# A change to a kernel

A Trainium2 kernel in Tile for eight cores. Each change is traced through the code before it is run; then its result is given, and at the end why.

## The inputs

From the reference program:

~~~python
D_MODEL = 1024
BATCH = 1
SEQ = 1024
DEPTH = 2
CHUNK = 64
N_AB = (DEPTH + 1) // 2
N_C = DEPTH // 2
RMS_EPS = 1e-6
RG_WIDTH = D_MODEL
RG_BLOCKS = 16
RG_BLOCK = RG_WIDTH // RG_BLOCKS
RG_CONV = 4
RG_C = 8.0
HG_HEADS = 8
HG_DK = D_MODEL // HG_HEADS
HG_DV = D_MODEL // HG_HEADS
HG_KW = HG_HEADS * HG_DK
HG_VW = HG_HEADS * HG_DV
AB_SPLITS = (RG_WIDTH, RG_WIDTH, HG_KW, HG_KW, HG_VW, HG_VW)
AB_IN = sum(AB_SPLITS)
AB_OUT = RG_WIDTH + HG_VW
RW_HEAD = 64
RW_HEADS = D_MODEL // RW_HEAD
RW_WIDTH = RW_HEADS * RW_HEAD
RW_DECAY_LORA = 64
RW_AAA_LORA = 64
RW_GN_EPS = 64e-5
kernel_name = "hybrid_rglru_hgrn2_rwkv7_trunk"
_first_inputs = setup_float32
_narrow_inputs = setup_float32
~~~

The reference program's inputs, by name, type and shape, before any split over the cores:

~~~text
x: bfloat16 [1, 1024, 1024]
pre_norm: bfloat16 [2, 1024]
post_norm: bfloat16 [2, 1024]
ab_w_in: bfloat16 [1, 1024, 6144]
ab_w_out: bfloat16 [1, 2048, 1024]
rg_conv_w: bfloat16 [1, 4, 1024]
rg_conv_b: bfloat16 [1, 1024]
rg_w_a: bfloat16 [1, 16, 64, 64]
rg_b_a: bfloat16 [1, 1024]
rg_w_x: bfloat16 [1, 16, 64, 64]
rg_b_x: bfloat16 [1, 1024]
rg_lambda: bfloat16 [1, 1024]
hg_lower_bounds: bfloat16 [3, 1024]
hg_out_norm: bfloat16 [1, 128]
rw_mu: bfloat16 [1, 6, 1024]
rw_w_in: bfloat16 [1, 4, 1024, 1024]
rw_w_out: bfloat16 [1, 1024, 1024]
rw_w0: bfloat16 [1, 1024]
rw_w1: bfloat16 [1, 1024, 64]
rw_w2: bfloat16 [1, 64, 1024]
rw_a0: bfloat16 [1, 1024]
rw_a1: bfloat16 [1, 1024, 64]
rw_a2: bfloat16 [1, 64, 1024]
rw_k_k: bfloat16 [1, 1024]
rw_k_a: bfloat16 [1, 1024]
rw_r_k: bfloat16 [1, 16, 64]
rw_ln_w: bfloat16 [1, 1024]
rw_ln_b: bfloat16 [1, 1024]
~~~

## The kernel

This version passes the check below. Parts that the changes do not touch are left out, as marked.

~~~python
import math
from contextlib import ExitStack
import numpy as np
import concourse.bass as bass
from concourse import mybir
from concourse.libnrt import PhysicalAddress, get_dma_mask_from_physical, logical_to_physical_core_id
CORES = ("core_a", "core_b", "hbm")
BF = mybir.dt.bfloat16
F32 = mybir.dt.float32
AF = mybir.ActivationFunctionType
OP = mybir.AluOpType
AX = mybir.AxisListType
RG = [list(range(8))]
LN_HALF = math.log(0.5)
DECAY = math.exp(-0.5)
def input_shard_spec():
    ch = CORES
    return {
        "x": (None, ch, None),
        "rg_conv_w": (None, None, ch), "rg_conv_b": (None, ch), "rg_b_a": (None, ch),
        "rg_b_x": (None, ch), "rg_lambda": (None, ch), "hg_lower_bounds": (None, ch),
        "rw_w0": (None, ch), "rw_a0": (None, ch), "rw_k_k": (None, ch), "rw_k_a": (None, ch),
        "rw_ln_w": (None, ch), "rw_ln_b": (None, ch), "rg_w_a": (None, ch, None, None),
        "rg_w_x": (None, ch, None, None), "rw_r_k": (None, ch, None),
        "rw_w2": (None, None, ch), "rw_a2": (None, None, ch),
    }
# ... lines 27 to 44 left out
DBG = None
def phys_of(arm, logical):
    return PhysicalAddress.from_phys(logical_to_physical_core_id(logical, arm.node_id_4, trn_type="TRN2"), node_id=arm.node_id_4)
def send_mask(arm, src, dst):
    return get_dma_mask_from_physical(*(logical_to_physical_core_id(c, arm.node_id_4, trn_type="TRN2") for c in (src, dst)))
def kernel(tc, ins, outs):
# ... lines 51 to 62 left out
    with st:
        P = st.enter_context(tc.sbuf_pool(name="persist", bufs=1))
        st.enter_context(stp)
        st.enter_context(stb)
        st.enter_context(st1)
        st.enter_context(st2)
        PS = stp.enter_context(tc.psum_pool(name="ps", bufs=1))
        WB = stb.enter_context(tc.sbuf_pool(name="weights", bufs=1))
        W = st1.enter_context(tc.sbuf_pool(name="work1", bufs=1, side="right"))
        cnt = [0]
        def T(pool, shape, dt, tag, bufs=1):
            cnt[0] += 1
            return pool.tile(shape, dt, name=f"{tag}_{cnt[0]}", tag=tag, bufs=bufs)
        def PJ():
            return T(PS, [128, 2, 512], F32, "pj", 2)
        def MM(dt=F32):
            return T(PS, [128, 512 if dt == F32 else 1024], dt, "mm", 4)
        def FT(n=1024):
            return T(W, [128, n], F32, "F", 5)
        def BT(n=1024):
            return T(W, [128, n], BF, "B", 9)
        def flat(ps):
            return ps[:].rearrange("p h f -> p (h f)")
        def v3(t, j=128):
            return t[:].rearrange("p (c j) -> p c j", j=j)
        def fl(t):
            return t[:].rearrange("p a b -> p (a b)")
        def dump(ap):
            t = T(P, [128, 1024], BF, "dump", 1)
            ve.tensor_copy(out=t[:], in_=ap)
            sy.dma_start(out=outs[0][0, 128 * ndump[0]:128 * ndump[0] + 128, :], in_=t[:])
            ndump[0] += 1
        EX = {n: T(P, [128, 8, 128], BF, "ex_" + n) for n in ("hr", "orr", "hid", "k", "r", "v", "g", "y")}
        EX["halo"] = T(P, [8, 1024], BF, "ex_halo")
        xT = T(WB, [128, 4, 8, 2, 128], BF, "big0")
        stc = ExitStack()
        st.enter_context(stc)
        cc = stc.enter_context(tc.collective(replica_groups=RG, shared_outs=[t[:] for t in EX.values()] + [xT[:]], sems=len(EX) + 4))
        sem_of = dict(zip(EX, cc.sems))
        def exchange(nm, src, **pat):
            dst = EX[nm]
            n = cc.remote_dma_broadcast_einops(dst[:], src, remote_sem=sem_of[nm], **pat)
            cc.wait_inc(sem_of[nm], n, acquire=[dst[:]])
            return dst
        def gather_x(j, src):
            sem = cc.sems[len(EX) + j]
            n = cc.remote_dma_broadcast_einops(xT[:, j], src, remote_sem=sem, repeat="R p k f -> S p R k f")
            cc.wait_inc(sem, n, acquire=[xT[:, j]])
        def a2a(nm, src):
            return exchange(nm, src[:], rearrange="R p S f -> S p R f")
        sync_dep = mybir.DependencyInfo(mybir.DependencyClass.Sync, mybir.DependencyReason.DATA)
        nosync_dep = mybir.DependencyInfo(mybir.DependencyClass.NoSync, mybir.DependencyReason.DATA)
        paced = []
        def paced_load(dst, src, n):
            k = 8 // n
            for q in range(n):
                d = sy.dma_start(out=dst[:, k * q:k * q + k, :], in_=src[:, k * q:k * q + k, :])
                if len(paced) > 1:
                    tc.add_manual_dep(d.ins, paced[-2].ins.name, sync_dep, reason="bounded prefetch")
                paced.append(d)
        x0 = T(P, [128, 1024], BF, "x0")
        sy.dma_start(out=x0[:], in_=ins["x"][0])
        C = T(P, [128, C_END], BF, "C")
# ... lines 126 to 129 left out
        def load_w(s):
            src = ins["ab_w_in"][0][:, bass.ds(pid * 128 + 1024 * s, 128)].rearrange("(k p) n -> p k n", p=128)
            return sy.dma_start(out=wi[:, :, s, :], in_=src)
# ... lines 133 to 139 left out
        def small(c0, n, src, t=spb):
            sy.dma_start(out=t[:, c0:c0 + n], in_=src)
# ... lines 142 to 185 left out
        def load_wr(m, tag):
            wr[m] = T(WB, [128, 8, 1024], BF, tag)
            paced_load(wr[m], ins["rw_w_in"][0, m].rearrange("(k p) d -> p k d", p=128), 4)
# ... lines 189 to 192 left out
        def col(c):
            return sp[:, c:c + 1]
# ... lines 195 to 200 left out
        def D1(c):
            return sc[:, c:c + 1]
# ... lines 203 to 210 left out
        man = ExitStack()
        st.enter_context(man)
        man.enter_context(tc.manual_schedule(engines={mybir.EngineType.Activation}))
        def lnexp():
            ac.preload_act_table_set("natural_log_exp_and_others")
        def silutanh():
            ac.preload_act_table_set("silu_and_others")
# ... lines 218 to 235 left out
        tc.add_manual_dep(late.ins, last.ins.name, sync_dep, reason="x first")
# ... lines 237 to 266 left out
        def proj_part(ps, sec, ks):
            for k in ks:
                for h in range(2):
                    pe.matmul(ps[:, h, :], lhsT=wi[:, k, sec, :], rhs=xT[:, k // 2, 4 * h:4 * h + 4, k % 2, :], start=(k == 0), stop=(k == 7))
        manpe = ExitStack()
        st.enter_context(manpe)
        manpe.enter_context(tc.manual_schedule(engines={mybir.EngineType.PE}))
        ps_f, ps_q = PJ(), PJ()
        proj_part(ps_f, 3, range(0, 2))
# ... lines 276 to 282 left out
        H = [slice(0, 512), slice(512, 1024)]
# ... lines 284 to 301 left out
        def split_exp(Gv, n, j):
            d = FT()
            dv = d[:].rearrange("p (c e j) -> p c e j", e=2, j=j)
            ref = Gv[:, :, 0, j - 1:j].to_broadcast([128, n, j])
            po.tensor_tensor(out=dv[:, :, 0, :], in0=ref, in1=Gv[:, :, 0, :], op=OP.subtract)
            po.tensor_tensor(out=dv[:, :, 1, :], in0=Gv[:, :, 1, :], in1=ref, op=OP.subtract)
            e = BT()
            ac.activation(out=e[:], in_=d[:], func=AF.Exp)
            return e
        def kq(e, j):
            o = BT()
            ov, ev = (t[:].rearrange("p (c e j) -> p c e j", e=2, j=j) for t in (o, e))
            kv, qv = (t[:].rearrange("p (c e j) -> p c e j", e=2, j=j) for t in (k1, qs))
            ve.tensor_tensor(out=ov[:, :, 0, :], in0=ev[:, :, 0, :], in1=kv[:, :, 0, :], op=OP.mult)
            ve.tensor_tensor(out=ov[:, :, 1, :], in0=ev[:, :, 1, :], in1=qv[:, :, 1, :], op=OP.mult)
            return o
# ... lines 318 to 339 left out
        KT = T(W, [128, 8, 128], BF, "KT")
# ... lines 341 to 362 left out
        V = T(W, [128, 8, 128], BF, "V")
# ... lines 364 to 390 left out
        U = T(W, [128, 8, 128], BF, "U")
        for g in range(2):
# ... lines 393 to 397 left out
            for t in ts:
                if t == 0:
                    ve.tensor_copy(out=U[:, 0, :], in_=zs[t])
                else:
                    lastu = ve.scalar_tensor_tensor(out=U[:, t, :], in0=U[:, t - 1, :], scalar=aend[:, t:t + 1], in1=zs[t], op0=OP.mult, op1=OP.add)
        hgm = C[:, C_HG:C_HG + 128].unsqueeze(1).to_broadcast([128, 4, 128])
# ... lines 404 to 417 left out
        tc.add_manual_dep(hsc.ins, lastu.ins.name, nosync_dep, reason="state chain first")
# ... lines 419 to 423 left out
        H = [slice(0, 512), slice(512, 1024)]
# ... lines 425 to 451 left out
        X = st2.enter_context(tc.sbuf_pool(name="work2", bufs=1, reuse_waits="tile", side="right"))
# ... lines 453 to 463 left out
        def F2(n=1024):
            return T(X, [128, n], F32, "F2", 1)
        def B2(n=1024):
            return T(X, [128, n], BF, "B2", 16)
# ... lines 468 to 476 left out
        for h in range(2):
            for k in range(8):
                pe.matmul(pm[h][:], lhsT=hr[:, k, :], rhs=wo[0][:, k, 512 * h:512 * h + 512], start=(k == 0), stop=False)
        for h in range(2):
            for k in range(8):
                pe.matmul(pm[h][:], lhsT=orr[:, k, :], rhs=wo[1][:, k, 512 * h:512 * h + 512], start=False, stop=(k == 7))
        wro = T(P, [128, 8, 1024], BF, "big2")
        paced_load(wro, ins["rw_w_out"][0].rearrange("(k p) d -> p k d", p=128), 4)
        H = [slice(0, 512), slice(512, 1024)]
        def rms2(srcs, c0):
            for h in range(2):
                jk = B2()
                ac.activation(out=jk[:, H[h]], in_=srcs[h], func=AF.Square, accum_out=D1(c0 + h))
            ve.tensor_tensor(out=D1(c0 + 2), in0=D1(c0), in1=D1(c0 + 1), op=OP.add)
            ac.activation(out=D1(c0 + 2), in_=D1(c0 + 2), func=AF.Ln, scale=1.0 / 1024, bias=D1(eps6))
            ac.activation(out=D1(c0 + 2), in_=D1(c0 + 2), func=AF.Exp, scale=-0.5)
            return D1(c0 + 2)
        pmw = F2()
        for h in range(2):
            ve.tensor_tensor(out=pmw[:, H[h]], in0=pm[h][:], in1=rows[:, 0, H[h]], op=OP.mult)
        r1 = rms2([pm[0][:], pm[1][:]], 32)
        x1 = T(P, [128, 1024], F32, "x1")
        x1w = B2()
        u1 = T(X, [128, 1024], BF, "u1")
        for h in range(2):
            ve.scalar_tensor_tensor(out=x1[:, H[h]], in0=pmw[:, H[h]], scalar=r1, in1=x0[:, H[h]], op0=OP.mult, op1=OP.add)
        ve.tensor_tensor(out=x1w[:, H[0]], in0=x1[:, H[0]], in1=rows[:, 1, H[0]], op=OP.mult)
        r2 = rms2([x1[:, H[0]], x1[:, H[1]]], 36)
        po.tensor_tensor(out=x1w[:, H[1]], in0=x1[:, H[1]], in1=rows[:, 1, H[1]], op=OP.mult)
        ve.tensor_scalar(out=u1[:], in0=x1w[:], scalar1=r2, scalar2=None, op0=OP.mult)
        hrow = exchange("halo", u1[127:128, :], repeat="R p f -> S (R p) f")
        pd, pu = [MM(), MM()], [MM(), MM()]
        dmat = C[:, C_D:C_D + 128]
        uT, dT = T(X, [128, 1024], BF, "uT"), T(X, [128, 1024], BF, "dT")
        for rhs, pp, dst, eng in ((dmat, pd, dT, ve), (ident, pu, uT, ac)):
            for h in range(2):
                for k in range(4):
                    pe.matmul(pp[h][:, 128 * k:128 * k + 128], lhsT=u1[:, 512 * h + 128 * k:512 * h + 128 * k + 128], rhs=rhs, start=(k == 0), stop=(k == 3))
                if eng is ac:
                    ac.activation(out=dst[:, H[h]], in_=pp[h][:], func=AF.Copy)
                else:
                    ve.tensor_copy(out=dst[:, H[h]], in_=pp[h][:])
        def mix(m, eng):
            t = B2()
            eng.tensor_tensor(out=t[:], in0=dT[:], in1=mu[:, m].rearrange("p a b -> p (a b)"), op=OP.mult)
            eng.tensor_tensor(out=t[:], in0=t[:], in1=uT[:], op=OP.add)
            c0 = v3(t)[:, :, 0]
            eng.tensor_tensor(out=c0, in0=c0, in1=fix[:, m, :], op=OP.add)
            return t
        silutanh()
        ph = MM()
        for k in range(8):
            pe.matmul(ph[:, 0:128], lhsT=wl[:, k, :], rhs=uT[:, 128 * k:128 * k + 128], start=(k == 0), stop=False)
        for k in range(8):
            pe.matmul(ph[:, 0:128], lhsT=wlm[:, k, :], rhs=dT[:, 128 * k:128 * k + 128], start=False, stop=False)
        phal = MM()
        for k in range(8):
            pe.matmul(phal[:, k:k + 1], lhsT=hrow[:, 128 * k:128 * k + 128], rhs=hal[:], start=True, stop=True)
        hcol = T(X, [128, 8], BF, "hcol")
        fix = T(X, [128, 4, 8], F32, "fix")
        ve.tensor_copy(out=hcol[:], in_=phal[:, 0:8])
        ve.tensor_tensor(out=fix[:], in0=muc[:, 0:4, :], in1=phal[:, 0:8].unsqueeze(1).to_broadcast([128, 4, 8]), op=OP.mult)
        for k in range(8):
            pe.matmul(ph[:, 0:1], lhsT=wlm[:, k, :], rhs=hcol[:, k:k + 1], start=False, stop=(k == 7))
        hid = T(X, [128, 128], BF, "hidt")
        ac.activation(out=hid[0:64, :], in_=ph[0:64, 0:128], func=AF.Tanh)
        ac.activation(out=hid[64:128, :], in_=ph[64:128, 0:128], func=AF.Copy)
        hf = fl(exchange("hid", hid[:], repeat="R p f -> S p R f"))
        mixes = {m: mix(m, ve) for m in (1, 3, 0, 2)}
        def send(nm, src):
            return cc.remote_dma_broadcast_einops(EX[nm][:], src[:], remote_sem=sem_of[nm], rearrange="R p S f -> S p R f")
        def recv(nm, n):
            cc.wait_inc(sem_of[nm], n, acquire=[EX[nm][:]])
            return EX[nm]
        def snd():
            return T(X, [128, 8, 128], BF, "snd", 2)
        def proj_piece(m, pp, s_):
            o = slice(128 * (s_ % 4), 128 * (s_ % 4) + 128)
            for k in range(8):
                pe.matmul(pp[s_ // 4][:, o], lhsT=wr[m][:, k, 128 * s_:128 * s_ + 128], rhs=mixes[m][:, 128 * k:128 * k + 128],
                          start=(k == 0 and s_ % 4 == 0), stop=(k == 7 and s_ % 4 == 3))
        def proj_half(m, pp, h):
            for k in range(8):
                pe.matmul(pp[:], lhsT=mixes[m][:, 128 * k:128 * k + 128], rhs=wr[m][:, k, 512 * h:512 * h + 512], start=(k == 0), stop=(k == 7))
        mandv = ExitStack()
        st.enter_context(mandv)
        mandv.enter_context(tc.manual_schedule(engines={mybir.EngineType.DVE}))
        pj = PJ()
        pk = [pj[:, 0, :], pj[:, 1, :]]
        sk = snd()
        for s_ in range(6):
            proj_piece(1, pk, s_)
        ac.activation(out=fl(sk)[:, H[0]], in_=pk[0], func=AF.Copy)
        thz = T(X, [128, 8, 129], F32, "thz")
        po.memset(thz[:, :, 0:1], 0.0)
        tha = B2()
        for h in range(2):
            pz = MM()
            pe.matmul(pz[:], lhsT=w2[0:64, :], rhs=hf[0:64, H[h]], start=True, stop=True)
            ac.activation(out=thz[:, 4 * h:4 * h + 4, 1:129], in_=pz[:].rearrange("p (c t) -> p c t", t=128), func=AF.Tanh, scale=0.5, bias=D1(14))
        pas = [MM(), MM()]
        for h in range(2):
            pe.matmul(pas[h][:], lhsT=w2[64:128, :], rhs=hf[64:128, H[h]], start=True, stop=True)
        for s_ in range(6, 8):
            proj_piece(1, pk, s_)
        ac.activation(out=fl(sk)[:, H[1]], in_=pk[1], func=AF.Copy)
        nk = send("k", sk)
        for h in range(2):
            ac.activation(out=tha[:, H[h]], in_=pas[h][:], func=AF.Tanh, scale=0.5, bias=D1(15))
        lnexp()
        Rc = T(X, [128, 8, 129], F32, "Rc")
        ac2 = T(X, [128, 2, 8], F32, "ac2")
        alr = T(X, [128, 8], F32, "alr")
        kp, hb, ksq, rn, kk = B2(), B2(), B2(), F2(), B2()
        def dscan(h):
            t4 = slice(4 * h, 4 * h + 4)
            ve.tensor_scalar(out=thz[:, t4, 1:129], in0=thz[:, t4, 1:129], scalar1=1.0, scalar2=None, op0=OP.add)
            ve.tensor_tensor_scan(out=fl(Rc)[:, 516 * h:516 * h + 516], data0=rm129[:, 516 * h:516 * h + 516],
                                  data1=fl(thz)[:, 516 * h:516 * h + 516], initial=0.0, op0=OP.mult, op1=OP.add)
        def dcentre(h):
            t4 = slice(4 * h, 4 * h + 4)
            ve.tensor_copy(out=ac2[:, 0, t4], in_=Rc[:, t4, 64])
            ve.tensor_tensor(out=Rc[:, t4], in0=Rc[:, t4], in1=ac2[:, 0, t4].unsqueeze(2).to_broadcast([128, 4, 129]), op=OP.subtract)
        dscan(0)
        dcentre(0)
        ve.tensor_scalar(out=kp[:], in0=tha[:], scalar1=D1(16), scalar2=D1(17), op0=OP.mult, op1=OP.add)
        dscan(1)
        ve.tensor_scalar(out=hb[:], in0=tha[:], scalar1=0.5, scalar2=0.5, op0=OP.mult, op1=OP.add)
        sg = snd()
        pg = [MM(), MM()]
        for h in range(2):
            proj_half(3, pg[h], h)
        rck = recv("k", nk)
        kr = fl(rck)
        for h in range(2):
            ve.tensor_tensor(out=ksq[:, H[h]], in0=kr[:, H[h]], in1=kr[:, H[h]], op=OP.mult)
            po.tensor_tensor(out=kp[:, H[h]], in0=kp[:, H[h]], in1=kr[:, H[h]], op=OP.mult)
        dcentre(1)
        pns = [MM(), MM()]
        for h in range(2):
            pe.matmul(pns[h][:], lhsT=blkk[:], rhs=ksq[:, H[h]], start=True, stop=True)
            ve.tensor_scalar(out=rn[:, H[h]], in0=pns[h][:], scalar1=1e-24, scalar2=None, op0=OP.max)
        EA, ER, EI = B2(), B2(), B2()
        def ei(h):
            t4 = slice(4 * h, 4 * h + 4)
            ac.activation(out=v3(EI)[:, t4], in_=Rc[:, t4, 1:129], func=AF.Exp, scale=0.5 * DECAY)
        def ea(h):
            t4 = slice(4 * h, 4 * h + 4)
            ac.activation(out=v3(EA)[:, t4], in_=Rc[:, t4, 0:128], func=AF.Exp, scale=-0.5 * DECAY)
        def rnorm(h):
            ac.activation(out=rn[:, H[h]], in_=rn[:, H[h]], func=AF.Ln, scale=1e9)
            ac.activation(out=rn[:, H[h]], in_=rn[:, H[h]], func=AF.Exp, scale=-0.5, bias=D1(lnhk))
        ac.activation(out=fl(sg)[:, H[0]], in_=pg[0][:], func=AF.Copy)
        ei(0)
        ea(0)
        ac.activation(out=fl(sg)[:, H[1]], in_=pg[1][:], func=AF.Copy)
        ng = send("g", sg)
        rnorm(0)
        rnorm(1)
        ei(1)
        ea(1)
        ac.activation(out=v3(ER), in_=Rc[:, :, 1:129], func=AF.Exp, scale=-0.5 * DECAY)
        SC = T(WB, [128, 8, 2, 4, 128], BF, "big0")
        BB = T(WB, [128, 8192], BF, "big1")
        AR = BB[:, 0:2048].rearrange("p (t a j) -> p t a j", t=8, a=2)
        Bt, Kt, BtT, KtT, vt = (BB[:, 2048 + 1024 * i:3072 + 1024 * i].rearrange("p (t j) -> p t j", t=8) for i in range(5))
        yg = BB[:, 7168:8192]
        for h in range(2):
            t4 = slice(4 * h, 4 * h + 4)
            po.tensor_tensor(out=Kt[:, t4], in0=v3(kp)[:, t4], in1=v3(EI)[:, t4], op=OP.mult)
        for h in range(2):
            t4 = slice(4 * h, 4 * h + 4)
            ve.tensor_tensor(out=hb[:, H[h]], in0=hb[:, H[h]], in1=EI[:, H[h]], op=OP.mult)
            ve.scalar_tensor_tensor(out=kk[:, H[h]], in0=kr[:, H[h]], scalar=col(S_KK), in1=rn[:, H[h]], op0=OP.mult, op1=OP.mult)
            ve.tensor_tensor(out=AR[:, t4, 0, :], in0=v3(kk)[:, t4], in1=v3(EA)[:, t4], op=OP.mult)
            ve.tensor_tensor(out=Bt[:, t4], in0=v3(hb)[:, t4], in1=v3(kk)[:, t4], op=OP.mult)
        mandv.close()
        ve.tensor_tensor(out=ac2[:, 1, 0:7], in0=Rc[:, 0:7, 128], in1=ac2[:, 0, 1:8], op=OP.add)
        ac.activation(out=alr[:, 0:7], in_=ac2[:, 1, 0:7], func=AF.Exp, scale=-0.5 * DECAY)
        manpe.close()
        man.close()
        stp.close()
        PS = st.enter_context(tc.psum_pool(name="ps2", bufs=1, reuse_waits="tile"))
        def M1(dt=F32):
            return T(PS, [128, 512 if dt == F32 else 1024], dt, "m", 6)
        def MW():
            return T(PS, [128, 512], F32, "w", 2)
        def g16(ap):
            return ap.rearrange("p (c j) -> p c j", j=64)
        load = [0.0, 0.0]
        def evac(dst, src, n=512):
            cd, ca = 0.06 + 0.00105 * n, 0.04 + 0.00086 * n
            i = 0 if load[0] + cd <= load[1] + ca else 1
            load[i] += (cd, ca)[i]
            if i == 0:
                ve.tensor_copy(out=dst, in_=src)
            else:
                ac.copy(out=dst, in_=src)
        manpe2 = ExitStack()
        st.enter_context(manpe2)
        manpe2.enter_context(tc.manual_schedule(engines={mybir.EngineType.PE}))
        m_first = [M1()]
        NN = T(WB, [128, 16, 2, 2, 128], BF, "big3")
        nfree = list(range(16))
        XX = T(X, [128, 4, 8, 128], BF, "mu")
        mA = C[:, C_MA:C_MA + 128].unsqueeze(1).unsqueeze(1).to_broadcast([128, 2, 2, 128])
        mR = C[:, C_MR:C_MR + 128].unsqueeze(1).unsqueeze(1).to_broadcast([128, 2, 2, 128])
        AtN = C[:, C_NEG:C_NEG + 128]
        got = {}
        def rproj(s_):
            if s_ == 0:
                got["pr"] = [MW(), MW()]
            proj_piece(0, got["pr"], s_)
        def rsend():
            sr = snd()
            for h in range(2):
                evac(fl(sr)[:, H[h]], got["pr"][h][:])
            got["nr"] = send("r", sr)
            recv("g", ng)
        def vproj(h):
            if h == 0:
                got["sv"] = snd()
            pp = MW()
            proj_half(2, pp, h)
            evac(fl(got["sv"])[:, H[h]], pp[:])
            if h == 1:
                got["nv"] = send("v", got["sv"])
                recv("r", got["nr"])
                for h in range(2):
                    t4 = slice(4 * h, 4 * h + 4)
                    ve.tensor_tensor(out=AR[:, t4, 1, :], in0=EX["r"][:, t4], in1=v3(ER)[:, t4], op=OP.mult)
                    load[0] += 0.34
        def vcentre():
            recv("v", got["nv"])
            vr = fl(EX["v"])
            vm = T(X, [128, 16], F32, "vm")
            ve.tensor_reduce(out=vm[:], in_=g16(vr), axis=AX.X, op=OP.add)
            ve.tensor_scalar(out=vm[:], in0=vm[:], scalar1=1.0 / 64, scalar2=None, op0=OP.mult)
            ve.tensor_tensor(out=g16(BB[:, 6144:7168]), in0=g16(vr), in1=vm[:].unsqueeze(2).to_broadcast([128, 16, 64]), op=OP.subtract)
            load[0] += 2.5
        def transposed(src, dst):
            p_ = M1(BF)
            for t in range(8):
                pe.transpose(p_[:, 128 * t:128 * t + 128], src[:, t, :], ident)
            evac(dst, p_[:].rearrange("p (t j) -> p t j", t=8), 1024)
        def scores(g, b):
            ps_ = [m_first.pop() if m_first else M1(), M1()]
            for a_ in range(2):
                t = 2 * g + a_
                for lhs, o in ((Bt, 0), (Kt, 128)):
                    for h in range(2):
                        hp = slice(64 * h, 64 * h + 64)
                        pe.matmul(ps_[h][:, 256 * a_ + o:256 * a_ + o + 128], lhsT=lhs[hp, t, :], rhs=AR[hp, t, b, :], start=True, stop=True)
            for h in range(2):
                pv = ps_[h][:].rearrange("p (t a j) -> p t a j", t=2, a=2)
                so = SC[:, 2 * g:2 * g + 2, h].rearrange("p t (a b) j -> p t a b j", b=2)[:, :, :, b, :]
                if b == 0:
                    ve.tensor_tensor(out=so, in0=pv, in1=mA, op=OP.mult)
                    load[0] += 0.6
                else:
                    evac(so, pv)
                    po.tensor_tensor(out=so, in0=so, in1=mR, op=OP.mult)
        def scoresA(g):
            scores(g, 0)
        def scoresR(g):
            scores(g, 1)
        def quad(ap):
            return ap.rearrange("p (q j) -> p q j", j=128)
        def xt(g):
            px = M1(BF)
            for a_ in range(2):
                for h in range(2):
                    o = 256 * a_ + 128 * h
                    pe.transpose(px[:, o:o + 128], SC[:, 2 * g + a_, h, 0, :], ident)
            evac(XX[:, g, 0:4, :], quad(px[:, 0:512]))
        FF = []
        WW = []
        def rhs0(g):
            if not WW:
                WW.append(T(WB, [128, 8192], BF, "big5"))
            p_ = M1()
            for a_ in range(2):
                t = 2 * g + a_
                pe.matmul(p_[:, 256 * a_:256 * a_ + 128], lhsT=AR[:, t, 0, :], rhs=AtN, start=True, stop=True)
                for h in range(2):
                    pe.matmul(p_[:, 256 * a_ + 128 + 64 * h:256 * a_ + 192 + 64 * h], lhsT=SC[:, t, h, 2, :], rhs=vt[:, t, 64 * h:64 * h + 64],
                              start=True, stop=True)
            evac(WW[0][:, 512 * g:512 * g + 512], p_[:])
        Nc = {(g, 0): [[SC[:, 2 * g + a_, h, 0, :] for h in range(2)] for a_ in range(2)] for g in range(4)}
        nslot = {}
        def power(g, lev):
            last = lev == 5
            nr = 64 if last else 128
            c0 = 128 - nr
            sl = nslot[g, lev + 1] = nfree.pop(0)
            pn_ = M1()
            for a_ in range(2):
                for h in range(2):
                    o = 256 * a_ + 128 * h
                    pe.matmul(pn_[0:nr, o + c0:o + 128], lhsT=XX[:, g, 2 * a_ + h, 0:nr], rhs=Nc[g, lev][a_][h][:, c0:128], start=True, stop=True)
            if lev < 5:
                px = M1()
                xc = 64 if lev == 4 else 128
                for a_ in range(2):
                    for h in range(2):
                        o = 256 * a_ + 128 * h
                        pe.matmul(px[:, o:o + xc], lhsT=Nc[g, lev][a_][h], rhs=XX[:, g, 2 * a_ + h, 0:xc], start=True, stop=True)
            nd = NN[:, sl].rearrange("p a b c -> p (a b) c")
            evac(nd[0:nr, :, c0:128], quad(pn_[:])[0:nr, :, c0:128], 4 * nr)
            if lev < 5:
                evac(XX[:, g, 0:4, 0:xc], quad(px[:])[:, :, 0:xc], 4 * xc)
            Nc[g, lev + 1] = [[NN[:, sl, a_, h, :] for h in range(2)] for a_ in range(2)]
        def apply(g, lev):
            last = lev == 6
            W4 = WW[0][:, 512 * g:512 * g + 512].rearrange("p (a b h k) -> p a b h k", a=2, b=2, h=2)
            pw = M1()
            pwv = pw[:].rearrange("p (a b h k) -> p a b h k", a=2, b=2, h=2)
            on_act = not last and load[0] + 0.62 > load[1] + 0.52
            for a_ in range(2):
                for h in range(2):
                    if last:
                        pe.matmul(pwv[64:128, a_, :, h, :], lhsT=Nc[g, 6][a_][h][0:64, 64:128], rhs=W4[0:64, a_, :, h, :], start=True, stop=True,
                                  tile_position=(0, 64))
                    else:
                        pe.matmul(pwv[:, a_, :, h, :], lhsT=Nc[g, lev][a_][h], rhs=W4[:, a_, :, h, :], start=True, stop=not on_act)
                        if on_act:
                            pe.matmul(pwv[:, a_, :, h, :], lhsT=ident, rhs=W4[:, a_, :, h, :], start=False, stop=True)
            lo = 64 if last else 0
            wv = WW[0][lo:128, 512 * g:512 * g + 512]
            if on_act:
                ac.copy(out=wv, in_=pw[lo:128, :])
                load[1] += 0.48
            else:
                ve.tensor_tensor(out=wv, in0=pw[lo:128, :], in1=wv, op=OP.add)
                load[0] += 0.6
            if lev > 0:
                nfree.append(nslot[g, lev])
        blk = C[:, C_BLK:C_BLK + 128]
        gst = T(X, [128, 16], F32, "gst")
        py = {}
        G = {}
        def setup():
            F4 = T(WB, [128, 4096], F32, "big4")
            G["Ps"] = F4[:, 0:1024].rearrange("p (t j) -> p t j", t=8)
            G["Wg"], G["Bg"] = F4[:, 1024:2048], F4[:, 2048:3072]
            G["q"] = [F4[:, 3072 + 256 * i:3328 + 256 * i] for i in range(4)]
            G["Ph"], G["RT"], G["St"], G["ysn"] = (WW[0][:, 2048 + 1024 * i:3072 + 1024 * i].rearrange("p (t j) -> p t j", t=8) for i in range(4))
            po.memset(G["St"][:, 0, :], 0.0)
        def wpart(t, b, h=None):
            w = WW[0][:, 512 * (t // 2) + 256 * (t % 2) + 128 * b:512 * (t // 2) + 256 * (t % 2) + 128 * b + 128]
            return w if h is None else w[:, 64 * h:64 * h + 64]
        def maps(t):
            if t < 7:
                p_ = M1()
                pe.matmul(p_[:, 0:128], lhsT=wpart(t, 0), rhs=BtT[:, t, :], start=True, stop=False)
                pe.matmul(p_[:, 0:128], lhsT=ident, rhs=ident, start=False, stop=True)
                pe.matmul(p_[:, 128:256], lhsT=BtT[:, t, :], rhs=wpart(t, 1), start=True, stop=False)
                pe.matmul(p_[:, 128:256], lhsT=KtT[:, t, :], rhs=vt[:, t, :], start=False, stop=True)
                ve.tensor_tensor(out=G["Ph"][:, t, :], in0=p_[:, 0:128], in1=blk, op=OP.mult)
                ve.scalar_tensor_tensor(out=G["Ps"][:, t, :], in0=p_[:, 128:256], scalar=alr[:, t:t + 1], in1=blk, op0=OP.mult, op1=OP.mult)
                load[0] += 0.45
            pr = M1()
            pe.matmul(pr[:, 0:128], lhsT=ident, rhs=AR[:, t, 1, :], start=True, stop=False)
            for h in range(2):
                pe.matmul(pr[64 * h:64 * h + 64, 0:128], lhsT=wpart(t, 0, h), rhs=SC[:, t, h, 1, :], start=False, stop=True,
                          tile_position=(0, 64 * h))
            evac(G["RT"][:, t, :], pr[:, 0:128], 128)
        def readout_local(t):
            if t % 2 == 0:
                py[t // 2] = MW()
            for h in range(2):
                oh = py[t // 2][:, 128 * (t % 2) + 64 * h:128 * (t % 2) + 64 * h + 64]
                pe.matmul(oh, lhsT=SC[:, t, h, 1, :], rhs=wpart(t, 1, h), start=(t % 2 == 0 and h == 0), stop=False)
                pe.matmul(oh, lhsT=SC[:, t, h, 3, :], rhs=vt[:, t, 64 * h:64 * h + 64], start=False, stop=False)
        def chain(t):
            if t < 7:
                p2 = M1()
                pe.matmul(p2[:, 0:128], lhsT=G["Ph"][:, t, :], rhs=G["St"][:, t, :], start=True, stop=True)
                ve.scalar_tensor_tensor(out=G["St"][:, t + 1, :], in0=p2[:, 0:128], scalar=alr[:, t:t + 1], in1=G["Ps"][:, t, :], op0=OP.mult, op1=OP.add)
                load[0] += 0.25
        def readout_state(t):
            pe.matmul(py[t // 2][:, 128 * (t % 2):128 * (t % 2) + 128], lhsT=G["RT"][:, t, :], rhs=G["St"][:, t, :], start=False, stop=(t % 2 == 1))
        def gate_silu():
            gc, sig, ex = B2(), B2(), F2()
            ve.tensor_scalar(out=gc[:], in0=fl(EX["g"]), scalar1=-40.0, scalar2=None, op0=OP.max)
            ac.activation(out=ex[:], in_=gc[:], func=AF.Exp, scale=-1.0)
            ac.activation(out=ex[:], in_=ex[:], func=AF.Ln, bias=D1(one_c))
            ac.activation(out=sig[:], in_=ex[:], func=AF.Exp, scale=-1.0)
            po.tensor_tensor(out=sig[:], in0=sig[:], in1=gc[:], op=OP.mult)
            G["gate"] = sig
            load[0] += 0.34
            load[1] += 2.85
        def bonus():
            rkr = B2()
            po.tensor_tensor(out=rkr[:], in0=kp[:], in1=fl(EX["r"]), op=OP.mult)
            hsr = T(X, [128, 2], BF, "hsr")
            po.tensor_tensor(out=hsr[:], in0=C[:, C_HS:C_HS + 2], in1=col(S_RK).to_broadcast([128, 2]), op=OP.mult)
            G["rkr"], G["hsr"] = rkr, hsr
        def gate_terms():
            rkr, hsr = G["rkr"], G["hsr"]
            pb = M1()
            for t in range(8):
                pe.matmul(pb[:, 2 * t:2 * t + 2], lhsT=rkr[:, 128 * t:128 * t + 128], rhs=hsr[:], start=True, stop=True)
            bon = T(X, [128, 16], F32, "bon")
            ve.tensor_copy(out=bon[:], in_=pb[:, 0:16])
            Wg, Bg, gr = G["Wg"], G["Bg"], G["gate"]
            po.tensor_tensor(out=quad(Wg), in0=v3(gr), in1=lnrows[:, 0, :].unsqueeze(1).to_broadcast([128, 8, 128]), op=OP.mult)
            po.tensor_tensor(out=g16(Bg), in0=g16(fl(EX["v"])), in1=bon[:].unsqueeze(2).to_broadcast([128, 16, 64]), op=OP.mult)
            po.tensor_tensor(out=quad(Bg), in0=quad(Bg), in1=lnrows[:, 1, :].unsqueeze(1).to_broadcast([128, 8, 128]), op=OP.add)
            po.tensor_tensor(out=Bg, in0=Bg, in1=gr[:], op=OP.mult)
        def norm(g):
            s4, cs = slice(4 * g, 4 * g + 4), slice(256 * g, 256 * g + 256)
            ysq, yw = G["q"][g % 2], G["q"][2 + g % 2]
            ac.activation(out=ysq, in_=py[g][:, 0:256], func=AF.Square)
            ve.tensor_tensor(out=yw, in0=py[g][:, 0:256], in1=G["Wg"][:, cs], op=OP.mult)
            ve.tensor_reduce(out=gst[:, s4], in_=g16(ysq), axis=AX.X, op=OP.add)
            ac.activation(out=gst[:, s4], in_=gst[:, s4], func=AF.Ln, scale=1.0 / 64, bias=D1(gneps))
            ac.activation(out=gst[:, s4], in_=gst[:, s4], func=AF.Exp, scale=-0.5)
            ve.tensor_tensor(out=g16(yw), in0=g16(yw), in1=gst[:, s4].unsqueeze(2).to_broadcast([128, 4, 64]), op=OP.mult)
            ve.tensor_tensor(out=yg[:, cs], in0=yw, in1=G["Bg"][:, cs], op=OP.add)
            load[0] += 1.4
            load[1] += 0.7
        def send_prep(g):
            pt_ = M1(BF)
            for t_ in range(2):
                pe.transpose(pt_[:, 128 * t_:128 * t_ + 128], yg[:, 256 * g + 128 * t_:256 * g + 128 * t_ + 128], ident)
            ac.activation(out=G["ysn"][:, 2 * g:2 * g + 2, :], in_=pt_[:, 0:256].rearrange("p (t j) -> p t j", t=2), func=AF.Copy)
        todo = [(-30 + s_, rproj, (s_,)) for s_ in range(8)]
        todo += [(-22, rsend, ()), (-12, scoresA, (0,)), (-11.5, scoresA, (1,)), (-11, vproj, (0,)), (-10.5, xt, (0,)), (-10.2, xt, (1,)),
                 (-10, vproj, (1,)), (-9.5, scoresA, (2,)), (-8.8, scoresA, (3,)), (-8.5, xt, (2,)), (-7.9, xt, (3,)),
                 (-6.5, gate_silu, ()), (-5, scoresR, (0,)), (-4.6, scoresR, (1,)), (-3.9, vcentre, ()), (-3.8, bonus, ()),
                 (-3, rhs0, (0,)), (-2.9, rhs0, (1,)), (-2.7, setup, ()), (-1.8, transposed, (Bt, BtT)), (-0.8, transposed, (Kt, KtT)),
                 (0.3, scoresR, (2,)), (0.8, scoresR, (3,)), (0.5, rhs0, (2,)), (0.6, rhs0, (3,)), (3.2, gate_terms, ())]
        for lev in range(6):
            todo += [(-9.2 + lev, power, (0, lev)), (-9 + lev, power, (1, lev))]
            a0 = -3.4 + lev if lev < 2 else -2.9 + lev
            todo += [(a0, power, (2, lev)), (a0 + 0.05, power, (3, lev))]
        for lev in range(7):
            todo += [(-2 + lev, apply, (0, lev)), (-1.95 + lev, apply, (1, lev)), (2.0 + lev, apply, (2, lev)), (2.6 + lev, apply, (3, lev))]
        for t in range(4):
            todo += [(5.2 + 0.2 * t, maps, (t,)), (5.3 + 0.2 * t, readout_local, (t,)), (6.2 + 0.5 * t, chain, (t,)), (6.6 + 0.5 * t, readout_state, (t,))]
        for t in range(4, 8):
            m0 = 9.1 + 0.1 * t - 0.4 if t < 6 else 9.7 + 0.1 * t - 0.6
            todo += [(m0, maps, (t,)), (m0 + 0.05, readout_local, (t,)), (10 + 0.5 * (t - 4), chain, (t,)), (10.4 + 0.5 * (t - 4), readout_state, (t,))]
        todo += [(7.7, norm, (0,)), (8.7, norm, (1,)), (9.0, send_prep, (0,)), (9.9, send_prep, (1,)), (11.0, norm, (2,)), (12.0, norm, (3,)),
                 (12.5, send_prep, (2,)), (13.5, send_prep, (3,))]
        for _, fn, arg in sorted(todo, key=lambda e: e[0]):
            fn(*arg)
        ysn = G["ysn"]
        vr = fl(EX["v"])
        manpe2.close()
        yrc = a2a("y", ysn)
        stc.close()
        wu2 = M1()
        for _ in range(8):
            pe.matmul(wu2[:], lhsT=ident, rhs=ysn[:, 4:8, :], start=True, stop=True)
        pf = [M1(), M1()]
        for h in range(2):
            for k in range(8):
                pe.matmul(pf[h][:], lhsT=yrc[:, k, :], rhs=wro[:, k, 512 * h:512 * h + 512], start=(k == 0), stop=(k == 7))
        pfw, ob = F2(), T(P, [128, 1024], BF, "ob")
        for h in range(2):
            ve.tensor_tensor(out=pfw[:, H[h]], in0=pf[h][:], in1=rows[:, 2, H[h]], op=OP.mult)
        r3 = rms2([pf[0][:], pf[1][:]], 40)
        Q = [slice(256 * q, 256 * q + 256) for q in range(4)]
        for q in range(4):
            ve.scalar_tensor_tensor(out=ob[:, Q[q]], in0=pfw[:, Q[q]], scalar=r3, in1=x1[:, Q[q]], op0=OP.mult, op1=OP.add)
        if DBG == 2:
            dump(x1[:])
            dump(yg)
            dump(ob[:])
            dump(kr)
            dump(kk[:])
            dump(kp[:])
            return
        allot = T(WB, [128, 4, 8, 256], BF, "big0")
        allo = [allot[:, q] for q in range(4)]
        with tc.collective(replica_groups=RG, shared_outs=[allot[:]], sems=4) as cg:
            for arm in tc.SwitchCoreId([mybir.EngineType.Pool]):
                root = arm.logical - arm.logical % 8
                if arm.logical == root:
                    cg.wait_entry_barrier(synchronizes=[allot[:]])
                    n = sum(send_mask(arm, root + r, root).bit_count() for r in range(1, 8))
                    for q in range(4):
                        cg.wait_inc(cg.sems[q], n, acquire=[allo[q]])
                else:
                    dst = phys_of(arm, root)
                    for q in range(4):
                        cg.remote_dma(allo[q][:, arm.logical % 8, :], ob[:, Q[q]], remote_sem=cg.sems[q], pid=dst.pnc, routing_id=dst.rid,
                                      dma_engine_mask=send_mask(arm, arm.logical, root))
        with tc.If(pid == 0):
            osrc = outs[0][0].rearrange("(r p) d -> p r d", p=128)
            sy.dma_start(out=osrc[:, 0, :], in_=ob[:])
            for q in range(4):
                (ac, sy)[q % 2].dma_start(out=osrc[:, 1:8, Q[q]], in_=allo[q][:, 1:8, :])
~~~

## The check

Each version is built for the chip and then run in the instruction-level simulator with its race detector on. The run must end, and the outputs must be finite and agree with the reference within bounds. A version can fail by a data race, a semaphore race, a deadlock, NaN or inf, wrong values, a read of memory that it has not written, or a refusal by the build. The simulator fills memory that was never written with NaN and refuses most reads of bytes that still belong to an earlier tile. Tile gives a tile its slot at its first write; tiles of one tag take their slots in the order in which the code first writes them, while other ready work may be reordered; a deadlock over slots is found when the kernel is built.

## Change 1, to the kernel above

~~~diff
--- before.py
+++ after.py
@@ -674,7 +674,7 @@
                 ac.copy(out=dst, in_=src)
         manpe2 = ExitStack()
         st.enter_context(manpe2)
-        manpe2.enter_context(tc.manual_schedule(engines={mybir.EngineType.PE}))
+        pass
         m_first = [M1()]
         NN = T(WB, [128, 16, 2, 2, 128], BF, "big3")
         nfree = list(range(16))
@@ -904,22 +904,20 @@
         todo = [(-30 + s_, rproj, (s_,)) for s_ in range(8)]
         todo += [(-22, rsend, ()), (-12, scoresA, (0,)), (-11.5, scoresA, (1,)), (-11, vproj, (0,)), (-10.5, xt, (0,)), (-10.2, xt, (1,)),
                  (-10, vproj, (1,)), (-9.5, scoresA, (2,)), (-8.8, scoresA, (3,)), (-8.5, xt, (2,)), (-7.9, xt, (3,)),
-                 (-6.5, gate_silu, ()), (-5, scoresR, (0,)), (-4.6, scoresR, (1,)), (-3.9, vcentre, ()), (-3.8, bonus, ()),
-                 (-3, rhs0, (0,)), (-2.9, rhs0, (1,)), (-2.7, setup, ()), (-1.8, transposed, (Bt, BtT)), (-0.8, transposed, (Kt, KtT)),
-                 (0.3, scoresR, (2,)), (0.8, scoresR, (3,)), (0.5, rhs0, (2,)), (0.6, rhs0, (3,)), (3.2, gate_terms, ())]
+                 (-0.5, gate_silu, ()), (-5.1, scoresR, (0,)), (-4.1, scoresR, (1,)), (-7.3, vcentre, ()), (-2.8, bonus, ()),
+                 (-5.6, rhs0, (0,)), (-5.5, rhs0, (1,)), (-3.9, setup, ()), (-1.8, transposed, (Bt, BtT)), (-0.8, transposed, (Kt, KtT)),
+                 (0.3, scoresR, (2,)), (1.2, scoresR, (3,)), (-3.3, rhs0, (2,)), (-3.2, rhs0, (3,)), (2.2, gate_terms, ())]
         for lev in range(6):
             todo += [(-9.2 + lev, power, (0, lev)), (-9 + lev, power, (1, lev))]
-            a0 = -3.4 + lev if lev < 2 else -2.9 + lev
-            todo += [(a0, power, (2, lev)), (a0 + 0.05, power, (3, lev))]
+            todo += [(-5.3 + lev, power, (2, lev)), (-5.25 + lev, power, (3, lev))]
         for lev in range(7):
-            todo += [(-2 + lev, apply, (0, lev)), (-1.95 + lev, apply, (1, lev)), (2.0 + lev, apply, (2, lev)), (2.6 + lev, apply, (3, lev))]
+            todo += [(-5.0 + lev, apply, (0, lev)), (-4.95 + lev, apply, (1, lev)), (-2.6 + lev, apply, (2, lev)), (-2.5 + lev, apply, (3, lev))]
         for t in range(4):
-            todo += [(5.2 + 0.2 * t, maps, (t,)), (5.3 + 0.2 * t, readout_local, (t,)), (6.2 + 0.5 * t, chain, (t,)), (6.6 + 0.5 * t, readout_state, (t,))]
+            todo += [(2.2 + 0.2 * t, maps, (t,)), (2.3 + 0.2 * t, readout_local, (t,)), (3.2 + 0.5 * t, chain, (t,)), (3.6 + 0.5 * t, readout_state, (t,))]
         for t in range(4, 8):
-            m0 = 9.1 + 0.1 * t - 0.4 if t < 6 else 9.7 + 0.1 * t - 0.6
-            todo += [(m0, maps, (t,)), (m0 + 0.05, readout_local, (t,)), (10 + 0.5 * (t - 4), chain, (t,)), (10.4 + 0.5 * (t - 4), readout_state, (t,))]
-        todo += [(7.7, norm, (0,)), (8.7, norm, (1,)), (9.0, send_prep, (0,)), (9.9, send_prep, (1,)), (11.0, norm, (2,)), (12.0, norm, (3,)),
-                 (12.5, send_prep, (2,)), (13.5, send_prep, (3,))]
+            todo += [(4.6 + 0.2 * (t - 4), maps, (t,)), (4.65 + 0.2 * (t - 4), readout_local, (t,)), (5.2 + 0.5 * (t - 4), chain, (t,)), (5.6 + 0.5 * (t - 4), readout_state, (t,))]
+        todo += [(4.61, norm, (0,)), (5.61, norm, (1,)), (5.7, send_prep, (0,)), (6.5, send_prep, (1,)), (6.3, norm, (2,)), (7.3, norm, (3,)),
+                 (8.5, send_prep, (2,)), (9.5, send_prep, (3,))]
         for _, fn, arg in sorted(todo, key=lambda e: e[0]):
             fn(*arg)
         ysn = G["ysn"]
~~~

### Trace

1. The diff by hunk.
 - Hunk 1: `manpe2.enter_context(tc.manual_schedule(...PE))` becomes `pass`; the PE order of the whole second phase (pools `ps2`, tags "m" and "w") is now chosen by the scheduler.
 - Hunk 2, first list: `gate_silu`, `scoresR`, `vcentre`, `bonus`, `rhs0`, `setup` and `gate_terms` get new keys; this touches SC, vt, WW, F4, St and tags "B2" and "F2".
 - `power` for g=2,3 starts at -5.3; `apply` starts at -5.0 (g=0) and -2.6 (g=2). This touches XX, NN and `nfree`.
 - `maps`, `readout_local`, `chain`, `readout_state`, `norm` and `send_prep` move earlier; this touches `py` (tag "w", 2 slots), G and yg.

2. Is `manpe2` still well formed? It is an `ExitStack()` that is entered and later closed by `manpe2.close()`; empty, it closes without effect. The first-phase stack was closed by `manpe.close()` beforehand.

3. The order from the new keys, up to the first applies and with power at levels 1 to 4 left out: rproj -30..-23, rsend -22, scoresA0 -12, scoresA1 -11.5, vproj0 -11, xt0, xt1, vproj1 -10, scoresA2 -9.5, power(0,0) -9.2, power(1,0) -9, scoresA3 -8.8, xt2 -8.5, xt3 -7.9, vcentre -7.3, rhs0(0) -5.6, rhs0(1) -5.5, power(2,0) -5.3, power(3,0) -5.25, scoresR0 -5.1, apply(0,0) -5.0.
 - `rhs0` reads `SC[:, t, h, 2, :]`, which `scores(g, 0)` writes (a=1, b=0 gives index 2), and `vt`, which is `BB[:, 6144:7168]`, written by vcentre at -7.3.
 - vcentre uses `got["nv"]`, set in vproj(1) at -10. Each producer is traced first.

4. Does `nfree.pop(0)` ever meet an empty list? Pops before any push: power(0,0..5) is 6, power(1,0..5) is 6, power(2,0), (2,1), (3,0), (3,1) are 4. That is 16 of 16. The last pop is power(1,5) at -9+5 = -4, and the first push is apply(0,1) at -5.0+1 = -4.0. The keys tie exactly and the sort is stable; power stands earlier in `todo`. Either order would serve, since the 16th pop still finds one entry. apply(0,1) and (1,1) leave 14; power(2,2) and (3,2) at -3.3 and -3.25 make 16; apply(0,2) and (1,2) leave 14; power(2,3) and (3,3) make 16; apply(0,3), (1,3), (2,1), (3,1) leave 12. Afterwards it only falls. The count fits with nothing to spare.

5. Are slots reused while a reader is still to come? apply(g,lev) pushes slot (g,lev); its other reader, power(g,lev), comes earlier: -9.2+lev against -5.0+lev, and -5.3+lev against -2.6+lev. Its writer, power(g,lev-1), is at -6.3+lev for g=2. A new evac into the slot is therefore traced after both readers, and Tile orders it.

6. Is WW filled before apply? rhs0(2) -3.3 and rhs0(3) -3.2 precede apply(2,0) -2.6 and apply(3,0) -2.5. rhs0(0) creates `WW[0]`, so setup at -3.9 finds it. St is columns 4096 to 5119, while W4 ends at 2048: disjoint.

7. maps(0..3) run at 2.2 to 2.8. apply(0,6) and (1,6) are at 1.0 and 1.05, scoresR1 at -4.1, BtT at -1.8 and KtT at -0.8. maps(4) is at 4.6, after apply(2,6) 3.4, apply(3,6) 3.5, scoresR2 0.3 and scoresR3 1.2. gate_terms at 2.2 finds G["gate"] (-0.5), G["rkr"] (-2.8) and Wg (setup). chain(0) 3.2, chain(3) 4.7, chain(4) 5.2 and chain(6) 6.2 each follow maps(t); maps(6) is at 5.0. readout_state(7) at 7.1 reads St[7], from chain(6).

8. norm(0) 4.61 follows readout_state(1) 4.1; norm(1) 5.61 follows 5.1; norm(2) 6.3 follows readout_state(5) 6.1; norm(3) 7.3 follows readout_state(7) 7.1. The send_preps at 5.7, 6.5, 8.5 and 9.5 follow their norms.

9. Tag "w" has two slots. py[0] is made at 2.3, py[1] at 2.7, py[2] at 4.65 and py[3] at readout_local(6), 5.05. py[2] follows norm(0) at 4.61. But py[3] needs py[1]'s slot, whose last users, readout_state(3) at 5.1 and norm(1) at 5.61, are traced later. Is this a deadlock? With PE held to program order, readout_local(6) would stand ahead of readout_state(3) on PE and neither could go. Here PE is no longer manual. readout_state(3) needs St[3] from chain(2) at 4.2 and RT[3] from maps(3), neither touching py[3]; norm(1) needs DVE, ACT and Bg. DVE and ACT were released by `mandv.close()` and `man.close()`. So readout_state(3) is ready work that may overtake the waiting matmul, py[1] is freed, and py[3] gets its slot.

10. Could tag "m" tie the knot? Its tiles are first written in code order. Around 5.05 come chain(3), maps(5), maps(6), maps(7) and chain(4), then chain(5) and send_prep(0) at 5.7, chain(6) at 6.2 and send_prep(1) at 6.5. None before norm(1)'s needs reads py[3]. send_prep(1) waits on norm(1), which waits on no later "m" tile. Each earlier "m" tile is released by its own evac. No cycle.

11. With a free PE order, can a `start` clear bits under an open sum? The Trainium skill's PSUM page says a first_mm matmul clears the whole bank's bits on its quadrants. In `readout_local` only h=0 of even t has start. In `apply` the `on_act` pair is start, then identity, per (a_, h). Swapping a later start ahead of the identity matmul would break the sum. All these operands come ready together: one evac writes all of `Nc` for (g, lev), and `ident` is old. Between two PE writes to one tile Tile gives queue order, and the PSUM page says matmuls complete in program order. In proj_piece, s_=1..3 have no start, so mixing after s_=0, k=0 clears no bits.

12. Other tags. "F2" has one buffer: gate_silu's `ex` comes after rn's last read in kk and before pfw. For "B2", bonus's rkr now precedes gc and sig; of about 20 tiles the jk, x1w, mixes and tha have ended, so fewer than 16 live.

13. Collectives: the sends stay in the order r, v, y. `recv("v")` moves to -7.3, after its send at -10 on every core, and each semaphore keeps one wait. The new `load` balance only shifts evac between DVE and ACT, both of which may read PSUM.

14. Weighing: the riskiest new access is the first write of py[3] while py[1] is open. It is closed because the same diff removes the PE manual schedule, so readout_state(3) can go ahead. Next is `nfree`, exactly 16. If it fails, a slot deadlock is likeliest, then a wrong sum from PE reordering. The forecast is a pass.

Verdict before the run: it passes the check (chance of passing: 77 in 100).

### Result

The version passed the check.

## Why change 1 passed

A near version deadlocked:

~~~text
concourse.bass_interp.DeadlockException: Deadlock detected!
Tile w_306_1944 (needed by I-1945, InstMatmult from kernel.py::849) is waiting for a slot of tag 'w' of pool 'ps2' (bufs=2); all of that tag's slots are held by w_290_1844, w_300_1908.
If the tiles on a line above must be live at the same time, raise bufs= for their tag or give some of them another tag.
Core 0, ins I-1946, InstMatmult from kernel.py::850 deadlocked waiting for instruction I-1945, InstMatmult from kernel.py::849 to start in instruction I-1946
Core 0, ins I-1947, InstMatmult from kernel.py::849 deadlocked waiting for instruction I-1946, InstMatmult from kernel.py::850 to start in instruction I-1947
[cut]
~~~

From that version to this one:

~~~diff
--- before.py
+++ after.py
@@ -675,5 +675,5 @@
         manpe2 = ExitStack()
         st.enter_context(manpe2)
-        manpe2.enter_context(tc.manual_schedule(engines={mybir.EngineType.PE}))
+        pass
         m_first = [M1()]
         NN = T(WB, [128, 16, 2, 2, 128], BF, "big3")
~~~

The place most likely to break is tag "w" of `ps2`, two slots. The new keys trace `readout_local(6)`, which makes `py[3]`, at 4.65 + 0.4 = 5.05. At that point `py[1]` still awaits `readout_state(3)` (3.6 + 1.5 = 5.1) and `norm(1)` (5.61), and `py[2]` (from 4.65) awaits `readout_state(5)` and `norm(2)`.

The near version kept `tc.manual_schedule(engines={mybir.EngineType.PE})`. The first matmul of `readout_local(6)` then stood on PE ahead of `readout_state(3)`, which had to run before a slot could free.

The message agrees. Counting `T` calls by the new keys gives 10 from `py[1]` to `py[2]` and 6 from `py[2]` to `py[3]`, exactly w_290, w_300, w_306. So I-1945 is that first `readout_local(6)` matmul, and I-1946 the next.

With `pass`, PE is not held to code order. `readout_state(3)` needs only `RT`, `St` and `py[1]`, so it may overtake; then `norm(1)` reads `py[1]` and its slot frees. The rule, stated under "The check", is that first writes within a tag keep code order while other ready work may be reordered. That PE was pinned by the removed line follows from the message and the one-line difference. No run on the chip is shown.

The trace in hindsight. The forecast was right. Step 9 decided it and named the same pair, `py[3]` waiting on `py[1]`, that the near version's message shows by tile numbers.

Step 4 is false in "Afterwards it only falls": after 12 slots in use, `power(2,4)` and `power(3,4)` at -1.3 and -1.25 raise it to 14. The peak of 16 is right, so the finding stands.

Step 10 is false in "released by its own evac": `chain` and several others release theirs by a direct `ve` operation.

Step 11 is false at level 0 in "one evac writes all of `Nc` for (g, lev)": `Nc[g, 0]` lies in `SC`, which `scores(g, 0)` writes with one `ve.tensor_tensor` for each `h`. It also partly guessed at how the scheduler orders ready matmuls; the pass settles that for the simulator's run only. It likewise settles the doubts over "m" and `nfree`.

Step 13 is false in "only shifts evac": `load` also decides `on_act` in `apply`, which adds or drops the identity matmuls on PE. Both forms give the same sum, so the finding stands.

To carry over. When work is re-keyed under a pinned engine order, check for each tag whether a new tile's first write on that engine precedes the same engine's last use of the tile whose slot it needs; unpinning that engine can remove such a cycle.
